# A change to a kernel

A Trainium2 kernel in raw Bass. Each change is traced through the code before it is run; then its result is given, and at the end why.

## The inputs

From the reference program:

~~~python
D_MODEL = 1024
BATCH = 1
SEQ = 256
DEPTH = 2
DEC_BATCH = 8
DEC_SEQ = 4
PAST_LEN = 2048
PAGE_SIZE = 128
N_EVEN = (DEPTH + 1) // 2
N_ODD = DEPTH // 2
H_A = 4
DK_A = D_MODEL // 16
DV_A = D_MODEL // 8
GK_RANK = 16
GATE_NORM = 16.0
GLA_CHUNK = 16
POOL_WINDOWS = (2, 4, 8, 16)
POOL_CH = D_MODEL // 2
POOL_GROUP = POOL_CH // len(POOL_WINDOWS)
POOL_BUF = max(POOL_WINDOWS) - 1
IN_A = 2 * H_A * DK_A + 2 * H_A * DV_A + GK_RANK + POOL_CH
MIX_A = H_A * DV_A + POOL_CH
H_C = 4
DK_C = D_MODEL // H_C
DV_C = 2 * DK_C
RET_CHUNK = 64
IN_C = 2 * H_C * DK_C + 2 * H_C * DV_C
MIX_C = H_C * DV_C
N_EXPERTS = 64
N_GROUPS = 8
TOPK_GROUPS = 4
TOP_K = 8
D_EXPERT = D_MODEL // 4
D_SHARED = D_MODEL // 4
ROUTED_SCALE = 2.5
P_DIM = 256
ALPHA = (2.0 * DEPTH) ** 0.25
BETA = (8.0 * DEPTH) ** -0.25
NORM_EPS = 1e-5
kernel_name = 'gla_pool_retnet_moe_deepnorm_step'
F32 = jnp.float32
~~~

The reference program's inputs, by name, type and shape:

~~~text
x_prompt: float32 [1, 256, 1024]
x_sample: float32 [8, 4, 1024]
state_gla: float32 [1, 8, 4, 64, 128]
state_pool: float32 [1, 8, 15, 512]
state_ret: float32 [1, 8, 4, 256, 512]
p_prompt: float32 [2, 1, 256, 256]
p_sample: float32 [2, 8, 4, 256]
w_in_a: float32 [1, 1024, 2064]
w_gk2: float32 [1, 16, 256]
b_gk: float32 [1, 256]
g_norm_a: float32 [1, 128]
w_pool: float32 [1, 4, 128, 128]
b_pool: float32 [1, 4, 128]
pool_scale: float32 [1, 512]
w_out_a: float32 [1, 1024, 1024]
w_in_c: float32 [1, 1024, 6144]
w_out_c: float32 [1, 2048, 1024]
ln1_g: float32 [2, 1024]
ln1_b: float32 [2, 1024]
ln2_g: float32 [2, 1024]
ln2_b: float32 [2, 1024]
w_router: float32 [2, 1024, 64]
router_bias: float32 [2, 64]
w_exp_gate: float32 [2, 64, 1024, 256]
w_exp_up: float32 [2, 64, 1024, 256]
w_exp_down: float32 [2, 64, 256, 1024]
w_sh_gate: float32 [2, 1024, 256]
w_sh_up: float32 [2, 1024, 256]
w_sh_down: float32 [2, 256, 1024]
w_ple_gate: float32 [2, 1024, 1024]
w_ple_proj: float32 [2, 256, 1024]
~~~

## The kernel

This version passes the check below. Parts that the changes do not touch are left out, as marked.

~~~python
from contextlib import ExitStack
import numpy as np
import concourse.bass as bass
from concourse import mybir
F32 = mybir.dt.float32
F32R = mybir.dt.float32r
U32 = mybir.dt.uint32
I32 = mybir.dt.int32
ALU = mybir.AluOpType
ACT = mybir.ActivationFunctionType
AX = mybir.AxisListType
P = 128
D = 1024
SEQ = 256
# ... lines 15 to 17 left out
TS = NSEQ * DSEQ
T = SEQ + TS
CH = [(0, 128), (128, 128), (256, TS)]
ORD = (0, 2, 1)
KC = D // P
DEPTH = 2
H = 4
# ... lines 25 to 30 left out
PBUF = 15
# ... lines 32 to 57 left out
class Cut:
    def __init__(self, ap, size):
        self.ap, self.size, self.at = ap, size, 0
    def take(self, n):
        a = self.ap[:, self.at:self.at + n]
        self.at += n
        assert self.at <= self.size, (self.at, self.size)
        return a
# ... lines 66 to 107 left out
def odd_schedule():
    steps = []
    for h in range(H):
# ... lines 111 to 113 left out
        if h:
            seqs = [("seqs", h - 1, b) for b in range(0, NSEQ, 2)]
            rest = [("state", h - 1, 0), ("outp", h - 1, 0), seqs[0], ("norm", h - 1, 0)] + seqs[1:]
            rest += [("outs", h - 1, 0), ("norm", h - 1, 1)]
# ... lines 118 to 121 left out
    h = H - 1
    seqs = [("seqs", h, b) for b in range(0, NSEQ, 2)]
    steps += [("state", h, 0), ("outp", h, 0), seqs[0], ("norm", h, 0), seqs[1], ("out", 0, 0), seqs[2]]
    steps += [("out", 0, 1), seqs[3], ("outs", h, 0), ("out", 1, 0), ("norm", h, 1), ("out", 1, 1)]
    steps += [("out", 2, 0), ("out", 2, 1), ("fold", 2, 0), ("fold", 2, 1)]
    return steps
def group_order():
    g = []
    def xt(tag, chunks):
        g.extend((tag, j, q) for j in chunks for q in range(2))
    def out(tag, chunks=range(3)):
        g.extend((tag, j, n) for j in chunks for n in range(2))
        if 2 in chunks and tag[:2] in ("ou", "pg"):
# ... lines 135 to 141 stand in the diff
            g.extend(("qk", f) for f in range(4))
            g.extend(("v", j) for j in range(3))
            g.append(("spT",))
# ... lines 145 to 150 left out
            g.extend(("att", h) for h in range(H))
# ... lines 152 to 155 left out
        else:
            for kind, h, i in odd_schedule():
                if kind == "scores":
                    g.extend((("ratt", h), ("kT", h), ("kTs", h)))
                elif kind == "state":
                    g.extend(("sp", h, e) for e in range(2))
                elif kind == "seqs":
# ... lines 163 to 165 left out
                elif kind == "outp":
                    g.extend(("roT", h, f) for f in range(2))
                elif kind == "outs":
                    g.append(("roTs", h))
                elif kind == "norm":
                    g.append(("rms", h, i))
                elif kind in ("out", "fold"):
# ... lines 173 to 177 left out
        xt(f"xTb{l}", range(3))
# ... lines 179 to 185 left out
        xt(f"xTc{l}", (0,))
        g.append((f"pg{l}", 0, 0))
        xt(f"xTc{l}", (2,))
        g.append((f"pg{l}", 0, 1))
        out(f"pw{l}", (2,))
        g.extend((f"pg{l}", 2, n) for n in range(2))
# ... lines 192 to 197 stand in the diff
               ("pw", 0, 0): 0, ("pw", 0, 1): 1, ("pw", 1, 0): 2, ("pw", 1, 1): 0, ("xTc", 0, 0): 3, ("xTc", 0, 1): 4,
               ("pg", 0, 0): 1, ("xTc", 2, 0): 7, ("xTc", 2, 1): 3, ("pg", 0, 1): 2, ("pw", 2, 0): 0, ("pw", 2, 1): 4,
               ("pg", 2, 0): 7, ("pg", 2, 1): 3, ("xTc", 1, 0): 5, ("xTc", 1, 1): 6,
               ("pg", "fold", 0): 0, ("pg", "fold", 1): 4, ("pg", 1, 0): 5, ("pg", 1, 1): 6}
ODD_GROUPS = ("qkh", "vv", "vstrips", "gg", "ratt", "kT", "kTs", "roT", "roTs", "sn", "sp", "rms", "out1")
def plan_groups():
    at, used, nxt, banks = {}, [0] * 8, 0, 8
    for name in group_order():
        if name[0].startswith("moe"):
            at[name] = list(used)
# ... lines 208 to 212 left out
        elif (name[0][:-1],) + name[1:] in FIXED_BANKS:
# ... lines 214 to 218 left out
        at[name] = (b, used[b])
        used[b] += 1
    return at
def plan_panels():
    p = []
    for l in range(DEPTH):
# ... lines 225 to 234 left out
        p += [((f"pg{l}", n), (f"pg{l}", ORD[-1], n)) for n in range(2)]
    return p
def trunk(nc, A, O, C):
# ... lines 238 to 251 left out
    with ExitStack() as ctx:
        def sb(name, cols, dt=F32):
            return ctx.enter_context(nc.sbuf_tensor(name, [P, cols], dt))
        names = {}
        def sem(*name):
            key = "_".join(map(str, name))
            if key not in names:
                names[key] = ctx.enter_context(nc.semaphore(key))
            return names[key]
        W = sb("weights", SLOTS * PW)
        Xb = sb("x_tok", 3 * D)
        XTb = sb("x_feat", KC * T)
# ... lines 264 to 270 stand in the diff
        YLOW = sb("y_low", 1024, F32R)
        TOH = sb("token_rows", 2 * T, F32R)
        STATE = sb("state", 1024)
        PS = ctx.enter_context(nc.psum_tensor("ps", [P, 8, 512], F32))
        xd = nc.dram_tensor("x_rows", (T, D), F32, kind="Internal").ap()
        X = Xb[:, :].rearrange("p (j n) -> p j n", j=3)
        XT = XTb[:, :].rearrange("p (c t) -> p c t", c=KC)
        LN = LNb[:, :].rearrange("p (k n) -> p k n", k=2)
        cc = Cut(CC[:, :], C[0].shape[1])
        ident, tri = cc.take(P), cc.take(P)
        iota = cc.take(BLK * 5)
        slotc = cc.take(3)
        tri8 = cc.take(64)
# ... lines 284 to 290 stand in the diff
        eps, zero1 = sm.take(1), sm.take(1)
        rbias = sm.take(E)
        bnst = sm.take(12)
        bnag = sm.take(6)
# ... lines 295 to 300 stand in the diff
        ce = Cut(CE, C[1].shape[1])
        keep, mcau, mcau_s = ce.take(T), ce.take(P).bitcast(U32), ce.take(TS).bitcast(U32)
# ... lines 303 to 328 left out
        KDM = SIDE[:, :].rearrange("p (i n) -> p i n", i=8)
# ... lines 330 to 337 left out
        dmask = co.take(4 * SEQ).rearrange("p (h t) -> p h t", h=4)
# ... lines 339 to 345 left out
        RV = [a.take(3 * 512).rearrange("p (j n) -> p j n", j=3) for _ in range(2)]
# ... lines 347 to 357 left out
        ln = Cut(LNb[:, :], 2 * D)
# ... lines 359 to 373 left out
        assert a.at >= PW + 4096 + 2 * T * 2 + 2 * 3 * E
# ... lines 375 to 384 left out
        XG = [a.take(D) for _ in range(2)]
# ... lines 386 to 390 left out
        WSD = SIDE[:, :].rearrange("p (f n) -> p f n", f=2)
        XGT = [XTb[:, D * i:D * i + D].rearrange("p (c t) -> p c t", c=KC) for i in range(2)]
        SG = [SIDE[:, 512 * i:512 * i + 512] for i in range(2)]
# ... lines 394 to 400 left out
        slot_full = [sem("panel_landed", s) for s in range(SLOTS)]
        phase_end = sem("phase_end")
# ... lines 403 to 409 stand in the diff
            ps = bank(name)
            if r == P:
                return [(ps, slice(0, 512))]
            return [(ps[TS * q:TS * q + TS, 0:P], slice(P * q, P * q + P)) for q in range(4)]
        def full(eng, name):
            b, u = GRP[name]
            eng.wait_ge(bank_full[b], u + 1)
        def emptied(eng, name):
            b, u = GRP[name]
            eng.wait_ge(bank_free[b], u + 1)
# ... lines 420 to 422 left out
        class Steps:
# ... lines 424 to 430 left out
            def run(self, ins):
                ins.then_inc(self.sem, 1)
                self.n += 1
                self.last = (self.sem, self.n)
            def free(self, ins, name):
                b, u = GRP[name]
                ins.then_inc(bank_free[b], 1)
                self.last = (bank_free[b], u + 1)
# ... lines 439 to 445 left out
            def tell(self, ins, s):
                k = self.counts.get(id(s), 0) + 1
                self.counts[id(s)] = k
                ins.then_inc(s, 1)
                self.last = (s, k)
# ... lines 451 to 466 left out
        def tokens(eng, dst, src, s):
            pr, sa = src
# ... lines 469 to 476 stand in the diff
                eng.dma_start(norm_place(l, k)[i], A[nm][l:l + 1, :].broadcast_to([P, D])).then_inc(sem("ln_in", l, k), 16)
        @block.sync
        def _(sp):
# ... lines 480 to 491 left out
            def split_cols(w, lo):
                s = w.rearrange("(p c) n -> p c n", c=KC)
                return lambda dst: [
                    (dst.rearrange("p (c n) -> p c n", c=KC)[:, 4 * k:4 * k + 4, :],
# ... lines 496 to 506 left out
            tokens(sp, X, (A["x_prompt"][0], A["x_sample"].rearrange("b s d -> (b s) d")), sem("x_in"))
            for l in range(DEPTH):
                if l % 2 == 0:
# ... lines 510 to 512 left out
                    sp.dma_start(wglr, wi.rearrange("(p c) n -> p c n", c=KC)[:, :, GCOL:GCOL + RANK]).then_inc(g, 16)
                    sp.dma_start(wgk2[0:RANK, :], A["w_gk2"][0]).then_inc(g, 16)
                    sp.dma_start(bgk, A["b_gk"][0].rearrange("(f p) -> p f", p=P), allow_slow_non_contiguous=True).then_inc(g, 16)
                    panel(("qk",), split_cols(wi, 0))
                    sp.dma_start(CE, C[1]).then_inc(sem("even_table"), 16)
                    sp.dma_start(spl[0:NSEQ * PBUF, :], A["state_pool"][0].rearrange("b t c -> (b t) c")).then_inc(sem("old_inputs"), 16)
                    panel(("v",), split_cols(wi, VCOL))
                    sp.dma_start(gnorm, A["g_norm_a"][0].rearrange("(p o) -> p o", o=1), allow_slow_non_contiguous=True).then_inc(s, 16)
                    sp.dma_start(bpool, A["b_pool"][0].rearrange("g p -> p g"), allow_slow_non_contiguous=True).then_inc(s, 16)
                    sp.dma_start(pscale, A["pool_scale"][0].rearrange("(g p) -> p g", p=P), allow_slow_non_contiguous=True).then_inc(s, 16)
                    sp.dma_start(wpool.rearrange("p (g n) -> p g n", g=4), A["w_pool"][0].rearrange("g c d -> c g d")).then_inc(s, 16)
                    panel(("u",), split_cols(wi, UCOL))
                    for f in range(2):
                        for r in range(2):
                            sp.dma_start(gs0[64 * r:64 * r + 64, f, :, :],
                                         A["state_gla"][0][:, 2 * f + r].rearrange("b k v -> k b v")).then_inc(s, 16)
# ... lines 529 to 560 left out
                for pr in range(2):
                    for k in range(3):
                        if NUM[(f"shgu{l}",)] + (4 if l % 2 == 0 else 2) == n0 + 3 * pr + k:
                            sp.wait_ge(phase_end, 4 * (2 * l + 1))
                            sp.dma_start(WR, A["w_router"][l].rearrange("(p c) n -> p (c n)", c=KC)).then_inc(sem("router_in"), 16)
                            sp.dma_start(rbias, A["router_bias"][l:l + 1, :].broadcast_to([P, E])).then_inc(sem("rbias_in"), 16)
                            sp.dma_start(WSD, A["w_sh_down"][l].rearrange("(f p) n -> p f n", p=P)).then_inc(sem("shared_down_in"), 16)
                            tokens(sp, PIN, (A["p_prompt"][l, 0], A["p_sample"][l].rearrange("b s d -> (b s) d")), sem("p_in"))
# ... lines 569 to 725 left out
        def odd_pe(pe, st, begin, end, feat, tok, fold):
            for kind, h, i in odd_schedule():
# ... lines 728 to 824 left out
                else:
                    pe.wait_ge(sem("headmix", h // 2), H)
# ... lines 827 to 832 left out
        def _(pe):
# ... lines 834 to 845 left out
            def transpose_x(tag, j, ready=None):
                if ready:
                    pe.wait_ge(*ready)
                r = CH[j][1]
                xc = X[0:r, j, :].rearrange("p (m c) -> p c m", c=KC)
                for q in range(2):
                    ps = begin((tag, j, q))
                    for c in range(4):
                        last = pe.transpose(ps[:, c * P:c * P + r], xc[:, 4 * q + c, :], ident[0:r, 0:r])
                    end(last, (tag, j, q))
# ... lines 856 to 859 left out
            def feat(name, lhs, n=KC):
                ps = begin(name)
                for c in range(n):
                    last = pe.matmul(ps[:, 0:T], lhs(c), XT[:, c, :], start=(c == 0), stop=(c == n - 1))
# ... lines 864 to 882 left out
            def fold(tag):
                for n in range(2):
                    emptied(pe, (tag, 2, n))
                    ps = begin((tag, "fold", n))
                    end(pe.matmul(ps[0:TS, :], fold4, strip_sums((tag, 2, n)), start=True, stop=True), (tag, "fold", n))
            pe.wait_ge(sem("const_in"), 16)
            pe.wait_ge(sem("x_in"), 32)
# ... lines 890 to 896 stand in the diff
                else:
                    odd_pe(pe, st, begin, end, feat, tok, fold)
                if l % 2 == 0:
                    for j, (o, r) in enumerate(CH):
                        pe.wait_ge(sem("mixed"), j + 1)
                        for n in range(2):
                            landed(pe, (f"out{l}", n))
# ... lines 904 to 912 stand in the diff
                wr = WR.rearrange("p (c n) -> p c n", c=KC)
                for c in range(KC):
                    q = c % 2
                    last = pe.matmul(ps[E * q:E * q + E, 0:T], wr[:, c, :], XT[:, c, :], start=(c < 2), stop=(c >= KC - 2))
                end(last, (f"router{l}",))
                landed(pe, (f"shgu{l}",))
                sg = wp(NUM[(f"shgu{l}",)]).rearrange("p (m c n) -> p m c n", m=2, c=KC)
# ... lines 920 to 922 left out
                emptied(pe, (f"router{l}",))
                ps = begin((f"scores{l}",))
                for j, (o, r) in enumerate(CH):
# ... lines 926 to 932 left out
                for j, (o, r) in enumerate(CH):
# ... lines 934 to 1107 left out
                emptied(pe, (f"pT{l}",))
                emptied(pe, (f"cum{l}",))
                landed(pe, (f"proj{l}",))
                proj = wp(NUM[(f"proj{l}",)])[:, 0:2048].rearrange("p (f n) -> p f n", f=2)
                def project(j):
                    o, r = CH[j]
                    for n in range(2):
                        tok((f"pw{l}", j, n), lambda c: PT[:, c, o:o + r], lambda c: proj[:, c, 512 * n:512 * n + 512], r, 2)
                def gate_logits(j, n):
                    o, r = CH[j]
                    landed(pe, (f"pg{l}", n))
                    w = wp(NUM[(f"pg{l}", n)]).rearrange("p (c n) -> p c n", c=KC)
                    tok((f"pg{l}", j, n), lambda c: XT[:, c, o:o + r], lambda c: w[:, c, :], r, KC)
                project(0)
                project(1)
                transpose_x(f"xTc{l}", 0, (sem("x_ln2", l), 1))
                have_xt(f"xTc{l}", (0,))
                gate_logits(0, 0)
                transpose_x(f"xTc{l}", 2, (sem("x_ln2", l), 2))
                gate_logits(0, 1)
                project(2)
                have_xt(f"xTc{l}", (2,))
                for n in range(2):
                    gate_logits(2, n)
                transpose_x(f"xTc{l}", 1, (sem("x_ln2", l), 3))
                fold(f"pg{l}")
# ... lines 1134 to 1139 stand in the diff
            st = Steps(act, sem("act_steps"))
            def copy(dst, src, **k):
                return act.activation(dst, src, ACT.Copy, **k)
            def x_half(tag, chunks):
                for j in chunks:
                    o, r = CH[j]
                    full(act, (tag, j, 0))
                    st.free(copy(XT[:, 0:4, o:o + r],
                                 bank((tag, j, 0)).rearrange("p (c t) -> p c t", c=4)[:, :, 0:r]), (tag, j, 0))
            def norm_root(l, k, i, j):
                act.wait_ge(sem("variance", l, k), i + 1)
                st.tell(act.activation(rstd[:, j:j + 1], bnag[:, 2 * j + 1:2 * j + 2], ACT.Sqrt, bias=eps), sem("std", l, k))
            def keep_strips(tag):
# ... lines 1153 to 1163 stand in the diff
                    act.wait_ge(sem("gate_logits"), 1)
                    st.run(act.activation(LB, LB, ACT.Exp, scale=-1.0))
                    st.tell(st.after.activation(LB, LB, ACT.Ln, bias=ones[:, 0:1]), sem("log_term"))
                    act.wait_ge(sem("summed"), 1)
                    st.tell(act.activation(EB, LB, ACT.Exp, scale=1.0 / 16), sem("decays"))
                    st.tell(act.activation(EN, LB, ACT.Exp, scale=-1.0 / 16), sem("decays"))
                    act.wait_ge(sem("to_end"), 1)
                    st.tell(act.activation(KDF, KDF, ACT.Exp, scale=1.0 / 16), sem("decays"))
                    for j, (o, r) in enumerate(CH):
# ... lines 1173 to 1195 left out
                    for name, hs, ts in ((("oT", 0), slice(0, 2), slice(0, SEQ)), (("oT", 1), slice(2, 4), slice(0, SEQ)),
# ... lines 1197 to 1200 left out
                        st.tell(act.activation(SQE[:, hs, ts], ps, ACT.Square), sem("sq"))
                        st.free(copy(AT[:, hs, ts], ps), name)
                    for f in range(2):
                        for i2 in range(2):
                            emptied(act, ("dS", 2, f, i2))
                    norm_rows(act, l, 1)
                    for j, (o, r) in enumerate(CH):
# ... lines 1208 to 1210 left out
                        st.free(act.activation(RSE[j % 2][:, :, 0:r], bank(("ms", j))[:, 0:H * r].rearrange("p (h t) -> p h t", h=H),
                                               ACT.Sqrt, bias=eps), ("ms", j))
                else:
                    def one_sequence(h, b):
                        if b > 1:
                            full(act, ("sn", h, b - 2, 1))
                        elif h:
                            full(act, ("sn", h - 1, NSEQ - 2 + b, 1))
                        st.tell(copy(KDB[b % 2], KH, scale=own_k[:, b:b + 1]), sem("sequence_keys"))
                    act.wait_ge(sem("odd_in"), 16)
                    for kind, h, i in odd_schedule():
                        if kind == "vv":
                            full(act, ("vv", h, i))
                            st.free(copy(RV[h % 2][:, i, :], bank(("vv", h, i))), ("vv", h, i))
                        elif kind == "vstrips":
                            full(act, ("vstrips", h, 0))
                            st.free(copy(O4, bank(("vstrips", h, 0))), ("vstrips", h, 0))
                        elif kind == "gg":
                            full(act, ("gg", h, i))
                            st.free(act.activation(MT[:, 4 * h + i, :], bank(("gg", h, i))[:, 0:T], ACT.Silu), ("gg", h, i))
                        elif kind == "scores":
                            full(act, ("kT", h))
# ... lines 1233 to 1242 stand in the diff
                            k, s = entry(h, 0)
                            slot_left(act, k)
                            for e in range(2):
                                full(act, ("sp", h, e))
                                st.free(copy(S0[s][:, e, :], bank(("sp", h, e))), ("sp", h, e))
                        elif kind == "seqs":
# ... lines 1249 to 1254 left out
                        elif kind == "outp":
                            for g in range(2):
                                full(act, ("roT", h, g))
                                if h and g == 0:
                                    act.wait_ge(sem("headmix", 0), h)
                                ps = bank(("roT", h, g)).rearrange("p (f t) -> p f t", f=2)
                                st.tell(act.activation(RSQ[:, 2 * g:2 * g + 2, 0:SEQ], ps, ACT.Square), sem("squares", 0))
                                st.free(copy(ROT[:, 2 * g:2 * g + 2, 0:SEQ], ps), ("roT", h, g))
                        elif kind == "outs":
                            full(act, ("roTs", h))
                            if h:
                                act.wait_ge(sem("headmix", 1), h)
                            ps = bank(("roTs", h))[:, 0:4 * TS].rearrange("p (f t) -> p f t", f=4)
                            st.tell(act.activation(RSQ[:, :, SEQ:T], ps, ACT.Square), sem("squares", 1))
                            st.free(copy(ROT[:, :, SEQ:T], ps), ("roTs", h))
                        elif kind == "norm":
                            ts = slice(SEQ, T) if i else slice(0, SEQ)
# ... lines 1272 to 1277 stand in the diff
                            keep_strips("out1")
                            norm_root(l, 1, h, h)
                if l % 2 == 0:
                    for j in range(3):
# ... lines 1282 to 1289 stand in the diff
                act.wait_ge(sem("scores_cleared"), l + 1)
                ps = bank((f"scores{l}",))
                st.run(act.activation(SC[:, 0:2, :], ps[:, 0:2 * E].rearrange("p (j e) -> p j e", j=2), ACT.Sigmoid))
# ... lines 1293 to 1350 left out
                def project(j):
                    o, r = CH[j]
# ... lines 1353 to 1356 left out
                def gate_half(i, n):
                    j = ORD[i]
                    r = CH[j][1]
# ... lines 1360 to 1365 left out
                    for n in range(2):
                        gate_half(i, n)
# ... lines 1368 to 1384 stand in the diff
            for f in range(2):
                full(dve, ("gk", f))
                st.free(TSc(LX[:, f, :], bank(("gk", f))[:, 0:T], bgk[:, f:f + 1], None, ALU.add), ("gk", f))
            st.after
            st.tell(STT(LB, LX, -1.0, LX, ALU.mult, ALU.max), sem("gate_logits"))
            st.after
            st.run(TSc(LX, LX, 0.0, None, ALU.min))
            dve.wait_ge(sem("log_term"), 1)
            st.after
            st.run(TT(LX, LX, LB, ALU.subtract))
            dve.wait_ge(sem("even_table"), 16)
            for f in range(2):
                st.after
                ins = dve.tensor_tensor_scan(LB[:, f, :], keep, LX[:, f, :], 0.0, ALU.mult, ALU.add)
                if f:
                    st.tell(ins, sem("summed"))
# ... lines 1401 to 1403 left out
            for f in range(2):
                for k, (o, n, c) in enumerate(((0, SEQ, CA), (SEQ, TS, DSEQ))):
                    b = LB[:, f, o:o + n].rearrange("p (i c) -> p i c", c=c)
                    ins = TT(KDF[:, f, o:o + n].rearrange("p (i c) -> p i c", c=c),
                             b[:, :, c - 1:c].broadcast_to([P, n // c, c]), b, ALU.subtract)
                    if f and k:
                        st.tell(ins, sem("to_end"))
# ... lines 1411 to 1484 left out
            for j, (o, r) in enumerate(CH):
# ... lines 1486 to 1491 left out
                st.tell(TT(mix, mix, att, ALU.mult), sem("mixed"))
        def odd_dve(dve, st, TT, TSc, STT, norm, residual):
            gam = [1.0 - 2.0 ** (-5.0 - h) for h in range(H)]
            dve.wait_ge(sem("odd_in"), 16)
            for kind, h, i in odd_schedule():
                if kind == "qkh" and i % 2:
# ... lines 1498 to 1512 left out
                    st.tell(TT(RQ[:, 2 * m + 1, :], RT[:, 0, :], RT[:, 1, :], ALU.add), sem("roped"))
                elif kind == "scores":
                    st.after
                    for e in range(2):
                        ins = dve.tensor_copy(KS4[:, e], RQ[:, 2 + e, SEQ:T].unsqueeze(1).broadcast_to([P, 4, TS]))
                        if e:
                            st.tell(ins, sem("sample_keys"))
# ... lines 1520 to 1530 left out
                    for e in range(2):
                        ins = TT(QM[:, e], RT[:, e, 0:TS].unsqueeze(1).broadcast_to([P, NSEQ, TS]), own_q, ALU.mult)
                        if e:
                            st.tell(ins, sem("sample_queries"))
# ... lines 1535 to 1543 left out
                    st.tell(TT(KH[64:128, :], KSC[64:128, :], KH[64:128, :], ALU.subtract), sem("keys_split"))
# ... lines 1545 to 1548 left out
                    st.run(TT(V4[32:64, :], v[32:64, :], V4[32:64, :], ALU.subtract))
                    st.tell(TT(V4[96:128, :], v[96:128, :], V4[96:128, :], ALU.subtract), sem("values_split"))
                elif kind == "seqs":
                    for b in (i, i + 1):
                        for e in range(2):
                            full(dve, ("sn", h, b, e))
                            s0 = S0[entry(h, b + 1)[1]][:, e, :]
                            st.free(STT(s0, s0, gam[h] ** DSEQ, bank(("sn", h, b, e)), ALU.mult, ALU.add), ("sn", h, b, e))
                elif kind in ("outp", "outs"):
# ... lines 1558 to 1560 left out
                    st.run(TT(RSQ[:, 0:2, ts], RSQ[:, 0:2, ts], RSQ[:, 2:4, ts], ALU.add))
                    st.after
                    st.tell(TT(RSQ[:, 0, ts], RSQ[:, 0, ts], RSQ[:, 1, ts], ALU.add), sem("squares_added", i))
                elif kind == "norm":
                    ts = slice(SEQ, T) if i else slice(0, SEQ)
                    n = ts.stop - ts.start
                    emptied(dve, ("rms", h, i))
# ... lines 1568 to 1571 left out
                    emptied(dve, ("gg", h, 3))
                    st.tell(TT(MT[:, 4 * h:4 * h + 4, ts], MT[:, 4 * h:4 * h + 4, ts], ROT[:, :, ts], ALU.mult),
                            sem("headmix", i))
                elif kind == "fold" or kind == "out" and h < 2:
# ... lines 1576 to 1584 stand in the diff
            st.after
            emptied(dve, (f"scores{l}",))
            dve.wait_ge(sem("rbias_in"), 16 * (l + 1))
            dve.wait_ge(sem("scores_cleared"), l + 1)
            st.run(TT(SEL, SC, rbias.unsqueeze(1).broadcast_to(R3), ALU.add))
# ... lines 1590 to 1594 left out
            st.run(TT(GS, G8[:, :, 0], G8[:, :, 1], ALU.add))
# ... lines 1596 to 1604 left out
            st.run(TT(GT8, GT8, GE8, ALU.add))
            st.after
            st.run(dve.tensor_reduce(RK, GT8.rearrange("p (g k) -> p g k", k=EG), AX.X, ALU.add))
            st.after
            st.run(TSc(RK, RK, TOPG - 0.5, None, ALU.is_lt))
# ... lines 1610 to 1612 left out
            st.run(TSc(GS, RK, BIG, -BIG, ALU.mult, ALU.add))
# ... lines 1614 to 1651 left out
            st.tell(dve.tensor_reduce(colmax, POS, AX.XY, ALU.max), sem("colmax"))
# ... lines 1653 to 1684 left out
            st.tell(TSc(flagi[0:1, :], flagf[0:1, :], BLK - 0.5, None, ALU.is_gt), sem("flag_ready"))
# ... lines 1686 to 1735 left out
            def summed(i):
                j = ORD[i]
                if j == 2:
                    name = (f"sum{l}", 2, 0)
                    full(dve, name)
                    for q in range(4):
                        x = X[0:TS, 2, 256 * q:256 * q + 256]
                        ins = STT(x, x, ALPHA, bank(name)[TS * q:TS * q + TS, 0:256], ALU.mult, ALU.add)
# ... lines 1744 to 1748 left out
                for n in range(2):
                    name = (f"sum{l}", j, n)
                    full(dve, name)
                    x = X[:, j, 512 * n:512 * n + 512]
                    st.free(STT(x, x, ALPHA, bank(name), ALU.mult, ALU.add), name)
# ... lines 1754 to 1760 stand in the diff
                for n in range(2):
                    emptied(dve, (f"pg{l}", "fold" if j == 2 else j, n))
                    cols = slice(512 * n, 512 * n + 512)
                    st.run(TT(SG[n][0:r, :], SG[n][0:r, :], PP[0:r, j, cols], ALU.mult))
                    x = X[0:r, j, cols]
                    st.after
                    st.tell(TT(x, x, SG[n][0:r, :], ALU.add), sem("gated", l))
                st.after
                st.tell(dve.nop(), sem("x_out", l))
# ... lines 1770 to 1775 stand in the diff
        @block.vector
        def _(dve):
            st = Steps(dve, sem("dve_steps"))
            TT, TSc, STT = dve.tensor_tensor, dve.tensor_scalar, dve.scalar_tensor_tensor
            def x_half(tag, chunks):
                for j in chunks:
                    o, r = CH[j]
                    full(dve, (tag, j, 1))
                    st.free(dve.tensor_copy(XT[:, 4:8, o:o + r],
                                            bank((tag, j, 1)).rearrange("p (c t) -> p c t", c=4)[:, :, 0:r]), (tag, j, 1))
            def residual(l, j, n):
                name, r = (f"out{l}", "fold" if j == 2 else j, n), CH[j][1]
                full(dve, name)
                x = X[0:r, j, 512 * n:512 * n + 512]
                st.free(STT(x, x, ALPHA, bank(name)[0:r, :], ALU.mult, ALU.add), name)
            def norm(l, k, i, j, done):
                r = CH[j][1]
                st.after
                for n in range(2):
                    st.run(dve.bn_stats(bnst[0:r, 6 * n:6 * n + 6], X[0:r, j, 512 * n:512 * n + 512]))
                st.after
# ... lines 1797 to 1815 stand in the diff
                    odd_dve(dve, st, TT, TSc, STT, norm, residual)
                if l % 2 == 0:
                    for j in range(3):
# ... lines 1819 to 1826 stand in the diff
            n_out = 0
            store(O["pool_sample"][0, :, 0:PBUF - DSEQ, :], A["state_pool"][0, :, DSEQ:PBUF, :], s)
            st.tell(pool.memset(QI, 0.0), sem("queries_zeroed"))
            st.run(pool.memset(UE[:, :, 0:PBUF], 0.0))
            for f in range(4):
                emptied(pool, ("u", f))
            emptied(pool, ("spT",))
            pool.wait_ge(sem("even_table"), 16)
            for f in range(4):
                emptied(pool, ("qk", f))
            for g, w in enumerate(WINDOWS):
                for kind in range(2):
# ... lines 1839 to 1848 left out
                    cur, step, k, ln = ext, 1, 0, PBUF + new
                    while step < w:
                        nxt = buf[k % 2]
                        st.after
                        st.run(pool.tensor_tensor(nxt[:, :, 2 * step - 1:ln], cur[:, :, 2 * step - 1:ln],
                                                  cur[:, :, step - 1:ln - step], ALU.add))
# ... lines 1855 to 1864 left out
                    ins = pool.tensor_tensor(dst, win, ext[:, :, PBUF:ln], ALU.subtract)
                    if kind:
                        st.tell(ins, sem("pool_d"))
# ... lines 1868 to 1882 left out
            pool.wait_ge(s, 16 * (1 + 1 + NSEQ + 2 * H))
        def odd_pool(pool, st, store):
            def rows(x):
                return x.rearrange("(p e) v -> p e v", e=2)
            def load(k):
                h, i = k // (NSEQ + 1), k % (NSEQ + 1)
                if i:
                    pool.dma_start(S0[k % NS0], rows(A["state_ret"][0, i - 1, h])).then_inc(sem("s0_in", k % NS0), 16)
            n = (NSEQ + 1) * H
            for k in range(NS0):
                load(k)
            for k in range(n):
                h, i = k // (NSEQ + 1), k % (NSEQ + 1)
                for e in range(2):
                    emptied(pool, ("sn", h, i - 1, e) if i else ("sp", h, e))
# ... lines 1898 to 1904 left out
        def experts_pool(pool, st, store, l):
# ... lines 1906 to 1912 left out
            def gather(u, s):
                pool.sem_inc(sem("gathers_begun"))
# ... lines 1915 to 1921 stand in the diff
            st.after
            for u in range(2):
# ... lines 1924 to 1941 left out
        def _(pool):
# ... lines 1943 to 1947 left out
            st.run(pool.memset(bnag, 1.0))
# ... lines 1949 to 1952 left out
            for l in range(DEPTH):
# ... lines 1954 to 1959 left out
                if l == DEPTH - 1:
                    for i, j in enumerate(ORD):
                        o, r = CH[j]
                        pool.wait_ge(sem("x_out", l), i + 1)
                        dst = O["y_prompt"][0, o:o + r, :] if j < 2 else O["y_sample"].rearrange("b s d -> (b s) d")
                        store(dst, X[0:r, j, :], sem("stored"))
# ... lines 1966 to 1995 left out
~~~

## The check

Each version is built for the chip and then run in the instruction-level simulator with its race detector on. The run must end, and the outputs must be finite and agree with the reference within bounds. A version can fail by a data race, a semaphore race, a deadlock, NaN or inf, wrong values, a read of memory that it has not written, or a refusal by the build. The simulator fills memory that was never written with NaN and refuses most reads of bytes that still belong to an earlier tile.

## Change 1, to the kernel above

~~~diff
--- before.py
+++ after.py
@@ -135,7 +135,7 @@
             at = g.index((tag, 2, 1)) + 1
             g[at:at] = [(tag, "fold", n) for n in range(2)]
     for l in range(DEPTH):
-        xt(f"xTa{l}", ORD)
+        xt(f"xTa{l}", ORD[2:] if l else ORD)
         if l % 2 == 0:
             g.append(("glr",))
             g.extend(("gk", f) for f in range(2))
@@ -192,6 +192,8 @@
         xt(f"xTc{l}", (1,))
         g.extend((f"pg{l}", "fold", n) for n in range(2))
         g.extend((f"pg{l}", 1, n) for n in range(2))
+        if l + 1 < DEPTH:
+            xt(f"xTa{l + 1}", ORD[:2])
     return g
 FIXED_BANKS = {("lists", 0): 0, ("lists", 1): 1, ("flag",): 2, ("rows", 0): 1, ("rows", 1): 2,
                ("sum", 0, 0): 3, ("sum", 0, 1): 4, ("sum", 1, 0): 5, ("sum", 1, 1): 6, ("sum", 2, 0): 7,
@@ -264,7 +266,7 @@
         LNb = sb("ln_rows", 2 * D)
         CC = sb("const", C[0].shape[1])
         SIDE = sb("side", 2048)
-        SMb = sb("small", 480)
+        SMb = sb("small", 544)
         ASZ = 16830
         AR = sb("arena", ASZ)
         SPLIT = sb("split", 1024, F32R)
@@ -284,7 +286,7 @@
         fold_all = cc.take(P)
         fold4 = fold_all[:, 0:TS]
         fold_halves = cc.take(E)
-        sm = Cut(SMb[:, :], 480)
+        sm = Cut(SMb[:, :], 544)
         ones = sm.take(P)
         onesA = sm.take(P)
         onesC = sm.take(P)
@@ -295,6 +297,7 @@
         rstd = sm.take(3)
         colmax, flagf = sm.take(1), sm.take(1)
         flagi = sm.take(1).bitcast(I32)
+        ln_cols = sm.take(8 * KC).rearrange("p (l k i c) -> p l k i c", l=DEPTH, k=2, i=2)
         a = Cut(AR[:, :], ASZ)
         MTE = a.take(8 * T).rearrange("p (f t) -> p f t", f=8)
         CE = a.take(C[1].shape[1])
@@ -403,7 +406,7 @@
         def bank(name):
             return PS[:, GRP[name][0], :]
         def strip_sums(name):
-            at = XTb if name[0] == "out0" else SIDE
+            at = STATE if name[0] == "out0" else SIDE
             o = 0 if name[0] == "out0" else D
             return at[:, o + 512 * name[2]:o + 512 * name[2] + 512]
         def parts(name, r):
@@ -469,8 +472,6 @@
             eng.dma_start(dst[:, 0:2, :], pr.rearrange("(j p) n -> p j n", p=P)).then_inc(s, 16)
             eng.dma_start(dst[0:TS, 2, :], sa).then_inc(s, 16)
         def norm_place(l, k):
-            if l % 2 and k == 1:
-                return dmask.rearrange("p h t -> p (h t)"), RV[0].rearrange("p j n -> p (j n)")[:, 0:D]
             return LN[:, 0, :], LN[:, 1, :]
         def norm_rows(eng, l, k):
             for i, nm in enumerate((f"ln{k}_g", f"ln{k}_b")):
@@ -890,7 +891,10 @@
             pe.wait_ge(sem("ones_set"), 1)
             for l in range(DEPTH):
                 for i, j in enumerate(ORD):
-                    transpose_x(f"xTa{l}", j, (sem("x_out", l - 1), i + 1) if l else None)
+                    if l == 0:
+                        transpose_x("xTa0", j)
+                    elif i == 2:
+                        transpose_x(f"xTa{l}", j, (sem("x_out", l - 1), i + 1))
                 have_xt(f"xTa{l}")
                 if l % 2 == 0:
                     even_pe(pe, st, begin, end, feat, tok)
@@ -904,9 +908,10 @@
                             w = wp(NUM[(f"out{l}", n)]).rearrange("p (t n) -> p t n", t=8)
                             tok((f"out{l}", j, n), lambda c: MTE[:, c, o:o + r], lambda c: w[:, c, :], r, 8)
                     fold(f"out{l}")
+                for j in range(2):
+                    transpose_x(f"xTb{l}", j, (sem("x_mid", l), j + 1))
                 st.phase()
-                for j in range(3):
-                    transpose_x(f"xTb{l}", j, (sem("x_mid", l), j + 1))
+                transpose_x(f"xTb{l}", 2, (sem("x_mid", l), 3))
                 have_xt(f"xTb{l}")
                 pe.wait_ge(sem("router_in"), 16 * (l + 1))
                 ps = begin((f"router{l}",))
@@ -1134,6 +1139,9 @@
                 have_xt(f"xTc{l}", (1,))
                 for n in range(2):
                     gate_logits(1, n)
+                if l + 1 < DEPTH:
+                    for i in range(2):
+                        transpose_x(f"xTa{l + 1}", ORD[i], (sem("x_out", l), i + 1))
                 st.phase()
         @block.scalar
         def _(act):
@@ -1153,11 +1161,28 @@
                 for n in range(2):
                     full(act, (tag, 2, n))
                     st.free(copy(strip_sums((tag, 2, n)), bank((tag, 2, n))), (tag, 2, n))
+            def x_affine(tag, l, k, chunks):
+                for j in chunks:
+                    o, r = CH[j]
+                    full(act, (tag, j, 0))
+                    if l == 0 and k == 1 and j == 0:
+                        act.wait_ge(sem("ln_cols_in"), 16 * 4 * DEPTH)
+                    for c in range(4):
+                        ins = act.activation(XT[:, c, o:o + r], bank((tag, j, 0))[:, c * P:c * P + r], ACT.Identity,
+                                             bias=ln_cols[:, l, k - 1, 1, c:c + 1], scale=ln_cols[:, l, k - 1, 0, c:c + 1])
+                        if c < 3:
+                            st.run(ins)
+                        else:
+                            st.free(ins, (tag, j, 0))
             act.wait_ge(sem("ones_set"), 1)
+            for l in range(DEPTH):
+                for k in (1, 2):
+                    for i, nm in enumerate((f"ln{k}_g", f"ln{k}_b")):
+                        act.dma_start(ln_cols[:, l, k - 1, i, :], A[nm][l].rearrange("(p c) -> p c", c=KC)).then_inc(sem("ln_cols_in"), 16)
             for l in range(DEPTH):
                 if l % 2:
                     act.dma_start(CO, C[2]).then_inc(sem("odd_in"), 16)
-                x_half(f"xTa{l}", ORD)
+                x_half(f"xTa{l}", ORD[2:] if l else ORD)
                 if l % 2 == 0:
                     full(act, ("glr",))
                     st.free(copy(glrT[0:RANK, :], bank(("glr",))[0:RANK, 0:T]), ("glr",))
@@ -1233,10 +1258,6 @@
                             st.run(copy(KD[:, 0, :], bank(("kT", h))[:, 0:256], scale=kdec[:, 0, h:h + 1]))
                             st.free(copy(KD[:, 1, :], bank(("kT", h))[:, 256:512], scale=kdec[:, 1, h:h + 1]), ("kT", h))
                         elif kind == "state":
-                            if h == H - 1:
-                                emptied(act, ("ratt", h))
-                                full(act, ("roTs", h - 1))
-                                norm_rows(act, l, 1)
                             act.wait_ge(sem("keys_split"), h + 1)
                             one_sequence(h, 0)
                             one_sequence(h, 1)
@@ -1272,6 +1293,9 @@
                             full(act, ("rms", h, i))
                             st.free(act.activation(RSQ[:, 0, ts], bank(("rms", h, i))[:, 0:ts.stop - ts.start], ACT.Sqrt,
                                                    bias=eps), ("rms", h, i))
+                            if h == H - 1 and i:
+                                act.wait_ge(sem("headmix", 1), H)
+                                norm_rows(act, l, 1)
                         elif kind == "out" and h < 2 and i:
                             norm_root(l, 1, h, h)
                         elif kind == "fold" and i == 0:
@@ -1282,8 +1306,9 @@
                         if j == 2:
                             keep_strips(f"out{l}")
                         norm_root(l, 1, j, j)
+                x_affine(f"xTb{l}", l, 1, range(2))
                 st.phase()
-                x_half(f"xTb{l}", range(3))
+                x_affine(f"xTb{l}", l, 1, (2,))
                 full(act, (f"router{l}",))
                 st.free(copy(RPART, bank((f"router{l}",))[:, 0:T]), (f"router{l}",))
                 full(act, (f"scores{l}",))
@@ -1368,17 +1393,19 @@
                 project(0)
                 norm_root(l, 2, 0, 0)
                 project(1)
-                x_half(f"xTc{l}", (0,))
+                x_affine(f"xTc{l}", l, 2, (0,))
                 norm_root(l, 2, 1, 2)
-                x_half(f"xTc{l}", (2,))
+                x_affine(f"xTc{l}", l, 2, (2,))
                 norm_root(l, 2, 2, 1)
                 gate_half(0, 0)
                 gate_half(0, 1)
                 project(2)
                 keep_strips(f"pg{l}")
-                x_half(f"xTc{l}", (1,))
+                x_affine(f"xTc{l}", l, 2, (1,))
                 gate(1)
                 gate(2)
+                if l + 1 < DEPTH:
+                    x_half(f"xTa{l + 1}", ORD[:2])
                 st.phase()
         def even_dve(dve, st, TT, TSc, STT):
             dve.wait_ge(sem("gate_in"), 16 * 3)
@@ -1576,9 +1603,12 @@
                     residual(1, h, i)
                     if i:
                         norm(1, 1, h, h, sem("x_mid", 1))
-        def experts_dve(dve, st, TT, TSc, STT, l, x_half, norm):
+        def experts_dve(dve, st, TT, TSc, STT, l, x_affine, affine, norm):
             R3 = [P, 3, E]
-            x_half(f"xTb{l}", range(3))
+            x_affine(f"xTb{l}", l, 1, (2,))
+            dve.wait_ge(sem("ln_in", l, 1), 32)
+            for j in range(3):
+                affine(l, 1, j)
             st.run(dve.memset(MSK, 0.0))
             st.run(dve.memset(POS, -1.0))
             st.run(dve.memset(TAB, 0.0))
@@ -1754,7 +1784,7 @@
             def turned(i):
                 summed(i)
                 norm(l, 2, i, ORD[i], sem("x_ln2", l))
-                x_half(f"xTc{l}", (ORD[i],))
+                x_affine(f"xTc{l}", l, 2, (ORD[i],))
             def gate(i):
                 j = ORD[i]
                 r = CH[j][1]
@@ -1770,6 +1800,9 @@
             turned(0)
             turned(1)
             turned(2)
+            dve.wait_ge(sem("ln_in", l, 2), 32)
+            for j in ORD:
+                affine(l, 2, j)
             gate(0)
             gate(1)
             gate(2)
@@ -1797,19 +1830,33 @@
                 st.tell(dve.bn_aggr(bnag[0:r, 2 * j:2 * j + 2], bnst[0:r, :]), sem("variance", l, k))
                 dve.wait_ge(sem("std", l, k), i + 1)
                 st.run(dve.reciprocal(rstd[:, j:j + 1], rstd[:, j:j + 1]))
-                if i == 0:
-                    dve.wait_ge(sem("ln_in", l, k), 32)
                 x = X[0:r, j, :]
                 st.after
-                st.run(TSc(x, x, bnag[0:r, 2 * j:2 * j + 1], rstd[0:r, j:j + 1], ALU.subtract, ALU.mult))
+                st.tell(TSc(x, x, bnag[0:r, 2 * j:2 * j + 1], rstd[0:r, j:j + 1], ALU.subtract, ALU.mult), done)
+            def affine(l, k, j):
+                r = CH[j][1]
+                x = X[0:r, j, :]
                 st.after
                 st.run(TT(x, x, norm_place(l, k)[0][0:r, :], ALU.mult))
                 st.after
-                st.tell(TT(x, x, norm_place(l, k)[1][0:r, :], ALU.add), done)
+                st.tell(TT(x, x, norm_place(l, k)[1][0:r, :], ALU.add), sem("x_affine", l, k))
+            def x_affine(tag, l, k, chunks):
+                for j in chunks:
+                    o, r = CH[j]
+                    full(dve, (tag, j, 1))
+                    if l == 0 and k == 1 and j == 0:
+                        dve.wait_ge(sem("ln_cols_in"), 16 * 4 * DEPTH)
+                    for c in range(4):
+                        ins = TSc(XT[:, 4 + c, o:o + r], bank((tag, j, 1))[:, c * P:c * P + r],
+                                  ln_cols[:, l, k - 1, 0, 4 + c:5 + c], ln_cols[:, l, k - 1, 1, 4 + c:5 + c], ALU.mult, ALU.add)
+                        if c < 3:
+                            st.run(ins)
+                        else:
+                            st.free(ins, (tag, j, 1))
             dve.wait_ge(sem("ones_set"), 1)
             dve.wait_ge(sem("const_in"), 16)
             for l in range(DEPTH):
-                x_half(f"xTa{l}", ORD)
+                x_half(f"xTa{l}", ORD[2:] if l else ORD)
                 if l % 2 == 0:
                     even_dve(dve, st, TT, TSc, STT)
                 else:
@@ -1819,8 +1866,11 @@
                         for n in range(2):
                             residual(l, j, n)
                         norm(l, 1, j, j, sem("x_mid", l))
+                x_affine(f"xTb{l}", l, 1, range(2))
                 st.phase()
-                experts_dve(dve, st, TT, TSc, STT, l, x_half, norm)
+                experts_dve(dve, st, TT, TSc, STT, l, x_affine, affine, norm)
+                if l + 1 < DEPTH:
+                    x_half(f"xTa{l + 1}", ORD[:2])
                 st.phase()
         def even_pool(pool, st, store):
             s = sem("even_out")
@@ -1915,7 +1965,7 @@
                 pool.indirect_dma_start(XG[u], None, xd, bass.IndirectOffsetOnAxis(ap=GI[u], axis=0),
                                         bounds_check=last_row, oob_is_err=False).then_inc(s, 16)
             for j, (o, r) in enumerate(CH):
-                pool.wait_ge(sem("x_mid", l), j + 1)
+                pool.wait_ge(sem("x_affine", l, 1), j + 1)
                 store(xd[o:o + r, :], X[0:r, j, :], sem("x_rows"))
             norm_rows(pool, l, 2)
             pool.wait_ge(sem("x_rows"), 48 * (l + 1))
~~~

### Trace

1. The hunks, in order.
- `group_order`: xTa1 chunks 0 and 2 move behind pg0. Chunk 1 stays at the layer start.
- `SMb` goes from 480 to 544 columns, and `ln_cols` takes 64.
- `strip_sums` for out0 moves from `XTb` to `STATE`.
- `norm_place` always gives `LN`.
- PE: xTb chunks 0 and 1 are transposed before the phase mark, as are xTa1 chunks 0 and 2.
- ACT: `x_affine`, eight DMAs into `ln_cols`, and a later `norm_rows(act, 1, 1)`.
- DVE: `norm` stops after the subtract and multiply; a separate `affine` runs later. `x_affine` evacuates the other half.
- Pool: the row stores wait for `x_affine` instead of `x_mid`.

2. Group order against PE issue. `ORD` is (0, 2, 1). Layer 0 lists 0, 2, 1, and PE transposes 0, 2, 1. At the end of layer 0 the list adds (0,0), (0,1), (2,0), (2,1) after `pg0, 1, n`. PE issues `gate_logits(1, n)`, then `ORD[0]` and `ORD[1]`. Layer 1 lists chunk 1, and PE issues it only under `i == 2`. The consumers use `ORD[:2]` and then `ORD[2:]`. All counts match, and `have_xt(f"xTa{l}")` still follows the last transpose.

3. Can the early xTa1 transposes deadlock? PE waits for `x_out` 1 and 2 of layer 0. DVE reaches those in gates 0 and 1, which need pg groups that PE has already issued. A bank still held by a pg group is freed by `gate` on ACT or by the gate operations, all placed before `x_half(f"xTa{l + 1}", ORD[:2])`. Every dependency points backwards.

4. Is XT overwritten while read? The first new write, XT[:, 0:4, 0:128] for xTb0, follows `full(act, (tag, j, 0))`. The Trainium skill's TensorE page states that matmuls start and complete in program order. The transpose is therefore complete only after qk, v, u and glr have read XT. For xTa1, the last reader is `gate_logits(1, n)`, also earlier on PE. The old strips in XTb shared columns with chunks 0 and 1, but they no longer live there.

5. Arithmetic of the new affine. X is read as `"p (m c) -> p c m"`, so feature m*8+c lands on partition m, chunk c. `ln_cols` comes from `"(p c) -> p c"`, giving g[8p+c] on partition p, column c. ACT uses c = 0..3 and DVE 4+c = 4..7. Index i = 0 is gamma and i = 1 is beta. ACT computes scale*x + bias from them; DVE does mult by index 0 and add index 1. The bank slice c*128 : c*128+r is [128, r], with r = 128 or 32, equal to the XT slice. Two fp32 pointer scalars share a dtype, and PSUM is a single tensor input, so both engines accept the form.

6. Size and count of `ln_cols`. 2*2*2*8 = 64 columns and 480+64 = 544. There are eight DMAs at 16 each, so 128, against `16 * 4 * DEPTH` = 128. ACT and DVE each wait for it at layer 0, k = 1, j = 0, before their first read. Only the full total is awaited, so no partial completion can satisfy it.

7. Does in-place `affine(l, 1, j)` race with PE reading X? It follows `x_affine(..., (2,))`, which waits for `full(dve, (tag, 2, 1))`, the last of the six transposes. For k = 2, `turned(2)` waits for `full` of xTc chunk 1, q = 1, the last in that series. All X reads are complete in both cases.

8. LN rows. `affine` waits for 32 on `ln_in`. Pool now waits for `x_affine` 1, 2, 3, then calls `norm_rows(pool, l, 2)`. The third increment sits on the last beta add, and each `st.after` chains the multiplies ahead of it. Layer k = 1 rows are therefore no longer read, and the stored `xd` rows hold affine values. `summed` scales X after affine too, so the residual uses the right tensor. For k = 2, `x_ln2` releases only the transposes.

9. Layer 1, k = 1 rows in LN. `ln = Cut(LNb...)` gives odd-layer tiles there; their list is left out. The new issue point follows `full(act, ("rms", 3, 1))`, so prior PE reads are done, and `headmix` 1 at 4, so the DVE head products are done. Does that wait hang? DVE's "norm" 1 needs `rms` freed, which ACT does one line earlier, and it precedes ("out", 1, 1). ACT then serves `norm_root` 1. DVE no longer needs `ln_in` inside `norm(1, 1, 0, ...)`, which occurs before that DMA. No cycle arises.

10. Deadlock around xTb. ACT makes std for chunks 0..2, DVE tells `x_mid` 1..3, and PE transposes 0 and 1 after the fold. Both evacuators call range(2) before their phase mark and chunk 2 after it. The order agrees for l = 0 and l = 1.

11. Out0 strips in `STATE`. Width 512*1+512 = 1024 fits exactly. PE reads them in fold after `emptied`. ACT writes them after `full(act, ("out0", 2, n))`, so earlier PE reads of STATE are over. Could a DMA still be reading STATE as the GLA output? Even-layer stores are awaited by `pool.wait_ge(s, 16 * (1 + 1 + NSEQ + 2 * H))` at the end of `even_pool`, and no printed ACT wait orders a strip write behind it. Which tile those stores read is left out, so this stays open.

12. Weighing. Orders, semaphore totals, shapes and feature layout all close. The riskiest printed access is the early XT write, closed by `full` on the transpose. Two unseen alias sets, STATE and the LN cut, leave a moderate risk of a data race; no printed line shows one. The forecast is a pass.

Verdict before the run: it passes the check (chance of passing: 69 in 100).

### Result

The version passed the check. It also gave the right result on a Trainium2 chip.

## Why change 1 passed

A near version failed with a data race:

~~~text
RaceCondition: Single-core race (core 0)
WRITE(arena) without proper synchronization with prior op WRITE(arena) that updates ln_in_1_1 to 32, but this WRITE only waited on ln_in_1_1 >= 0. Both are SDMA packets (numbered per (queue, engine) ring, over the whole run, in the order their producers registered them): prior is packets on HWDGE queue of Activation (qActDynamicHW) engines 0,1,2,3,4,5,6,7,8,9,10,11,12,13,14,15 (#12 on engine 0); current is packets on HWDGE queue of SP (qSPDynamicHW) engines 0,1,2,3,4,5,6,7,8,9,10,11,12,13,14,15 (#269 on engine 0): different DMA queues, and nothing but a waited semaphore orders packets across q [cut]
[cut]
~~~

From that version to this one:

~~~diff
--- before.py
+++ after.py
@@ -473,6 +473,4 @@
             eng.dma_start(dst[0:TS, 2, :], sa).then_inc(s, 16)
         def norm_place(l, k):
-            if l % 2 and k == 1:
-                return dmask.rearrange("p h t -> p (h t)"), RV[0].rearrange("p j n -> p (j n)")[:, 0:D]
             return LN[:, 0, :], LN[:, 1, :]
         def norm_rows(eng, l, k):
@@ -1261,8 +1259,4 @@
                             st.free(copy(KD[:, 1, :], bank(("kT", h))[:, 256:512], scale=kdec[:, 1, h:h + 1]), ("kT", h))
                         elif kind == "state":
-                            if h == H - 1:
-                                emptied(act, ("ratt", h))
-                                full(act, ("roTs", h - 1))
-                                norm_rows(act, l, 1)
                             act.wait_ge(sem("keys_split"), h + 1)
                             one_sequence(h, 0)
@@ -1300,4 +1294,7 @@
                             st.free(act.activation(RSQ[:, 0, ts], bank(("rms", h, i))[:, 0:ts.stop - ts.start], ACT.Sqrt,
                                                    bias=eps), ("rms", h, i))
+                            if h == H - 1 and i:
+                                act.wait_ge(sem("headmix", 1), H)
+                                norm_rows(act, l, 1)
                         elif kind == "out" and h < 2 and i:
                             norm_root(l, 1, h, h)
~~~

The weak place is the layer 1 `ln1` row load. `norm` used to hold `dve.wait_ge(sem("ln_in", l, k), 32)` before `st.phase()`. Change 1 moves that wait into `experts_dve`, after the mark. SP's next-phase loads wait on `sp.wait_ge(phase_end, 4 * (2 * l + 1))`, 12 for l = 1, which no longer implies that the rows have landed.

In the near version, `norm_place` put these rows in `dmask` and `RV[0]`, and the message reports an Activation-queue DMA into the arena followed by an SP-queue write with `ln_in_1_1 >= 0`. The SP load is likely one released by `phase_end`; its tile is not named. The rule, in the message and on the DMA page, is that only a waited semaphore orders DMAs on different queues.

This version returns `LN[:, 0, :], LN[:, 1, :]`, outside the arena. The next printed LN writer, `norm_rows(pool, l, 2)`, waits for `x_affine` at 3. DVE reaches that only after `ln_in` at 32 and its last row read. LN still holds odd-layer tiles, so the load moves behind `full(act, ("rms", h, i))` and `act.wait_ge(sem("headmix", 1), H)`. That later point is reachable because `norm(1, 1, 0, ...)` no longer waits for `ln_in`.

The trace in hindsight. The forecast was right. Steps 8 and 9 decide it: step 8 orders the next LN writer behind `x_affine` 3, and step 9 checks the new load point and its freedom from a cycle. The closing reasons are sound, but the trace never connects the `ln_in` wait, now past `st.phase()`, with SP's `phase_end` wait, and so does not see why the rows had to leave the arena. Step 12 ranks the early XT write as riskiest; the near run points to the row load instead. Step 9 rests on the left-out list of LN tiles, and step 11 on the left-out source tiles of the even-layer stores. The passing check reported no race at either place; the chip run gave the right result but does not by itself prove that ordering.

To carry over. When a wait for a DMA moves past a phase mark, check every DMA on another queue that the mark releases into the same buffer, and find which semaphore still orders the two writes.
